# A change to a kernel

A Trainium2 kernel in raw Bass. Each change is traced through the code before it is run; then its result is given, and at the end why.

## The inputs

From the reference program:

~~~python
D_MODEL = 1024
BATCH = 1
SEQ = 1024
DEPTH = 1
D_MIX = D_MODEL
SB_HEAD_DIM = 64
D_SB = D_MIX // 2
SB_HEADS = D_SB // SB_HEAD_DIM
BLOCK_Q = 128
D_LRU = D_MIX // 4
LRU_BLOCKS = 4
LRU_BLOCK = D_LRU // LRU_BLOCKS
LRU_CONV_WIDTH = 4
LRU_C = 8.0
D_CONF = D_MIX // 4
CONF_CONV_WIDTH = 31
D_IN = 3 * D_SB + 2 * D_LRU + 2 * D_CONF
N_GROUPS = 4
EXPERTS_PER_GROUP = 8
N_EXPERTS = N_GROUPS * EXPERTS_PER_GROUP
TOP_K_FINE = 2
D_EXPERT = D_MODEL // 2
MOE_BLOCK = 256
EPS = 1e-6
DEPTH_2 = 2
GRID_W = 64
CTX_LEN = 256
DEEPNORM_ALPHA = (2 * DEPTH_2) ** 0.25
DEEPNORM_BETA = (8 * DEPTH_2) ** -0.25
LN_EPS = 1e-6
N_EVEN = (DEPTH_2 + 1) // 2
N_ODD = DEPTH_2 // 2
GLA_HEADS = 4
GLA_DK = 64
GLA_DV = 128
GLA_QK_W = GLA_HEADS * GLA_DK
GLA_V_W = GLA_HEADS * GLA_DV
GLA_GATE_RANK = 16
GLA_TAU = 16.0
GLA_CHUNK = 64
MLA_HEADS = 8
MLA_NOPE = 64
MLA_ROPE = 32
MLA_V = 64
MLA_Q_RANK = 256
MLA_KV_RANK = 128
MLA_V_W = MLA_HEADS * MLA_V
MLA_SCALE = (MLA_NOPE + MLA_ROPE) ** -0.5
def setup_inputs(seed=0):
    out = dict(first_inputs(seed))
    for name, value in second_inputs(seed + 1).items():
        if name != "x":
            out[name + "_2"] = value
    return out
def setup_inputs(seed=0):
    import zlib
    import numpy as np
    out = dict(_drawn_inputs(seed))
    spreads = {}
    factors = {'k_norm_g': 2.785,
     'lru_ba': 8.0,
     'lru_bx': 6.201,
     'conf_ln_b': 4.255,
     'conf_pw_b': 2.903,
     'ctx_2': 8.0,
     'c_ctx_2': 4.153,
     'ada_b_2': 5.148,
     'gla_b_2': 8.0,
     'gla_norm_g_2': 8.0,
     'mla_q_norm_g_2': 8.0,
     'mla_w_uq_2': 6.905,
     'mla_kv_norm_g_2': 8.0,
     'sgu_b_2': 4.841}
    for name, (base, spread) in spreads.items():
        noise = np.random.default_rng([zlib.crc32(name.encode()), seed]).standard_normal(out[name].shape)
        drawn = base * np.exp(spread * noise) if base else spread * noise
        out[name] = jnp.asarray(drawn.astype(out[name].dtype))
    for name, factor in factors.items():
        out[name] = (out[name] * factor).astype(out[name].dtype)
    return out
~~~

## The kernel

This version passes the check below. Parts that the changes do not touch are left out, as marked.

~~~python
from contextlib import ExitStack
import concourse.bass as bass
from concourse import mybir
F32 = mybir.dt.float32
F32R = mybir.dt.float32r
I32 = mybir.dt.int32
U32 = mybir.dt.uint32
ALU = mybir.AluOpType
ACT = mybir.ActivationFunctionType
AX = mybir.AxisListType.X
ADD, SUB, MUL, MAX, MIN = ALU.add, ALU.subtract, ALU.mult, ALU.max, ALU.min
EPS = 1e-6
class Signal:
    settled = False
    def __init__(self, sem, step):
        self.sem, self.step, self.n, self.count = sem, step, 0, {}
    def up(self, *key):
        self.n += self.step
        assert not Signal.settled or self.count[key] == self.n, (self.sem, key)
        self.count[key] = self.n
        return self.sem, self.step
    def at(self, *key):
        return self.sem, self.count[key] if Signal.settled else self.count.get(key, 0)
class Later:
    def __init__(self, base, stage):
        self.base, self.stage = base, stage
    def up(self, *key):
        return self.base.up(self.stage, *key)
    def at(self, *key):
        return self.base.at(self.stage, *key)
# ... lines 31 to 39 left out
class On:
    def __init__(self, e):
        self.e, self.had = e, {}
    def wait_ge(self, sem, value):
        if value > self.had.get(id(sem), 0):
            self.had[id(sem)] = value
            self.e.wait_ge(sem, value)
# ... lines 47 to 49 left out
class Ring:
    def __init__(self, banks):
        self.banks, self.bank, self.before, self.empty = banks, {}, {}, {}
        self.start()
    def start(self):
        self.at, self.held = {}, {}
    def take(self, key, order):
        n = self.at.get(order, 0)
        self.at[order] = n + 1
        return self.take_bank(key, order[n % len(order)])
    def take_bank(self, key, b):
        self.bank[key] = b
        self.before[key] = self.held.get(b)
        self.held[b] = key
        return self.banks[b]
    def ps(self, *key):
        return self.banks[self.bank[key]]
# ... lines 67 to 70 left out
class Two:
    def __init__(self, hi, lo):
        self.hi, self.lo = hi, lo
T = 1024
NT = 8
# ... lines 76 to 86 left out
def constants():
# ... lines 88 to 91 left out
    parts = {
# ... lines 93 to 124 left out
def build(nc, A, out):
    constants_at = {}
    at = 0
# ... lines 128 to 134 left out
    with ctx:
# ... lines 136 to 140 left out
        PB = Ring([PSM[:, i, :] for i in range(8)])
        banks = PB.banks
# ... lines 143 to 176 left out
        def mm3(p, o, l, r, c, ls, rs, first, last):
            mm(p, o, l.hi[c][:, ls], r.hi[c][:, rs], first, False)
            mm(p, o, l.hi[c][:, ls], r.lo[c][:, rs], False, False)
            return mm(p, o, l.lo[c][:, ls], r.hi[c][:, rs], False, last)
        ALL = (0, 1, 2, 3, 4, 5, 6, 7)
        def take(p, *key, order=ALL):
            ps = PB.take(key, order)
            for count in PB.emptied(*key):
                p.wait_ge(*count)
            return ps
        def take_bank(p, b, *key):
            ps = PB.take_bank(key, b)
            for count in PB.emptied(*key):
                p.wait_ge(*count)
            return ps
# ... lines 192 to 205 left out
        class Pieces:
            def __init__(self, name, pieces, loads):
                self.pieces, self.loads = pieces, loads
                self.hi_done, self.lo_done = sig(name + "_hi"), sig(name + "_lo")
                self.prior, self.free = {}, {}
                slot = {}
                for i, (kb, _, _, _) in enumerate(pieces):
                    self.prior[i] = slot.get(kb)
                    slot[kb] = i
                self.name = name
                self.two = [self.rows(*x) for x in pieces]
            def rows(self, kb, srcs, R, n):
                w = R // 2 * n
                hi, lo = [], []
                for q in range(2):
                    h, l = self.halves(kb, w, q)
                    for r in range(R // 2):
                        hi.append(h[:, r * n:r * n + n])
                        lo.append(l[:, r * n:r * n + n])
                return Two(hi, lo)
# ... lines 226 to 232 left out
            def fetch(self, p, i, *first, found=None):
# ... lines 234 to 238 left out
                for j, (src, o, m) in enumerate(srcs):
                    p.e.dma_start(mem(self.raw(i), [R, n])[:, :, o:o + m], found if src is None else src
                                  ).then_inc(*self.loads[kb].up(self.name, i, j))
# ... lines 242 to 249 left out
            def split_scalar(self, p, i):
                kb, _, R, n = self.pieces[i]
                w = R // 2 * n
                p.wait_ge(*self.landed(i))
                for q in range(2):
                    h, _ = self.halves(kb, w, q)
                    p.e.activation(h, mem(self.raw(i), [R * n])[:, w * q:w * q + w], ACT.Copy).then_inc(*self.hi_done.up(i, q))
            def split_vector(self, p, i):
                kb, _, R, n = self.pieces[i]
                w = R // 2 * n
                p.wait_ge(*self.landed(i))
                for q in range(2):
                    h, l = self.halves(kb, w, q)
                    p.wait_ge(*self.hi_done.at(i, q))
                    p.e.tensor_tensor(l, mem(self.raw(i), [R * n])[:, w * q:w * q + w], h.bitcast(F32), SUB
                                      ).then_inc(*self.lo_done.up(i, q))
# ... lines 266 to 272 left out
        def proj3(p, key, w, col, src, t0, m=128, n=512, order=ALL):
            ps = take(p, *key, order=order)
            for c in range(8):
                last = mm3(p, ps[0:m, 0:n], w, src, c, slice(col, col + m), slice(t0, t0 + n), c == 0, c == 7)
# ... lines 277 to 283 left out
        def bn_row(p, s, i, src, arrived=None):
            if arrived is not None:
                p.wait_ge(*arrived)
            b = bnb[:, 12 * (i % 2):12 * (i % 2) + 12]
            p.e.bn_stats(b[:, 0:6], src[:, 0:512])
# ... lines 289 to 296 stand in the diff
            def all_there(self):
                return self.dve.at("lo", (self.n + self.g - 1) // self.g - 1, self.last)
# ... lines 299 to 305 stand in the diff
                    p.wait_ge(*self.pe.at(j // self.g, self.last))
            def stats_vector(self, p, arrived, q=None):
                for i in self.part(q):
                    for count in arrived(i):
                        p.wait_ge(*count)
                    bn_row(p, self.dve, i, self.get(i))
                self.mean_square_vector(p, q)
            def mean_square_vector(self, p, q=None):
                a, b = self.part(q)[0], self.part(q)[-1] + 1
                p.wait_ge(*self.dve.at("mv", b - 1))
                if not self.center:
                    p.then(p.e.tensor_tensor(sq8[:, a:b], mvv[:, a:b, 0], mvv[:, a:b, 0], MUL), self.dve, "sq", q)
                    p.e.tensor_tensor(sq8[:, a:b], sq8[:, a:b], mvv[:, a:b, 1], ADD).then_inc(*self.dve.up("ms", q))
            def stats_scalar(self, p, q=None):
                a, b = self.part(q)[0], self.part(q)[-1] + 1
                if not self.center:
                    p.wait_ge(*self.dve.at("ms", q))
                    src = sq8[:, a:b]
                else:
                    p.wait_ge(*self.dve.at("mv", b - 1))
                    src = mvv[:, a:b, 1]
                rsqrt(p, rs8[:, a:b], src, 1, self.act, "rs", q).then_inc(*self.act.up("rs", q))
            def center_vector(self, p, q=None):
                a, b = self.part(q)[0], self.part(q)[-1] + 1
                p.wait_ge(*self.act.at("rs", q))
                p.e.scalar_tensor_tensor(nb8[:, a:b], mvv[:, a:b, 0], -1.0, rs8[:, a:b], MUL, MUL).then_inc(*self.dve.up("nb", q))
            def norm_vector(self, p, q=None):
# ... lines 333 to 339 stand in the diff
                    else:
                        o = p.e.tensor_scalar(self.tmp[i], self.get(i), rs8[:, i:i + 1], None, MUL)
                    o.then_inc(*self.dve.up("norm", i))
            def norm_scalar(self, p, q=None):
# ... lines 344 to 350 stand in the diff
                    else:
                        o = p.e.activation(self.tmp[i], self.get(i), ACT.Copy, scale=rs8[:, i:i + 1])
                    o.then_inc(*self.act.up("norm", i))
# ... lines 354 to 356 left out
            def turn_tensor(self, p, half=None, cs=range(8), order=ALL):
                for q, c, m in self.blocks(half, cs):
                    ps = take(p, self.name, q, c, order=order)
                    for j in range(m):
                        i = self.g * q + j
                        p.wait_ge(*(self.dve if i % 2 else self.act).at("norm", i))
                        last = p.e.transpose(ps[:, 128 * j:128 * j + 128], self.tmp[i][:, c::8], cst("ident"))
                    last.then_inc(*self.pe.up(q, c))
            def split_scalar(self, p, half=None, cs=range(8)):
                for q, c, m in self.blocks(half, cs):
                    s_ = slice(128 * self.g * q, 128 * self.g * q + 128 * m)
                    src, h = PB.ps(self.name, q, c)[:, 0:128 * m], self.dst.hi[c][:, s_]
                    p.wait_ge(*self.pe.at(q, c))
# ... lines 370 to 376 stand in the diff
                                   self.act, "mod", q, c)
                        o = p.e.activation(h, src, ACT.Copy)
                    o.then_inc(*self.act.up("hi", q, c))
            def mod_vector(self, p, q, c, m):
                src = PB.ps(self.name, q, c)[:, 0:128 * m]
                p.wait_ge(*self.pe.at(q, c))
                p.e.tensor_scalar(src, src, self.scale[:, c:c + 1], self.shift[:, c:c + 1], MUL, ADD).then_inc(*self.dve.up("mod", q, c))
            def split_vector(self, p, half=None, cs=range(8)):
                p.wait_ge(*self.dve.at("norm", self.part(half)[-1] // 2 * 2 + 1 if self.n > 1 else 0))
# ... lines 386 to 392 stand in the diff
                        o = p.e.scalar_tensor_tensor(l, src, self.scale[:, c:c + 1], h.bitcast(F32), MUL, SUB)
                    else:
                        o = p.e.tensor_tensor(l, src, h.bitcast(F32), SUB)
                    o.then_inc(*self.dve.up("lo", q, c))
                    PB.frees((self.name, q, c), self.dve.at("lo", q, c))
        consts_in, columns_in, gates_in, g1_in = load("consts_in"), load("columns_in"), load("gates_in"), load("g1_in")
        x_in = [load(f"x{i}_in") for i in range(NT)]
        pro_pe, pro_act, pro_dve, pro_pool = sig("pro_pe"), sig("pro_act"), sig("pro_dve"), sig("pro_pool")
        g1, gq, gk = small(8), small(1), small(1)
        rows = mem(150, [256])
# ... lines 403 to 418 left out
        def prologue_pool(p):
# ... lines 420 to 423 left out
            p.e.dma_start(rows[0:31, :], A["conf_dw_w"][0]).then_inc(*columns_in.up("dw"))
            for r, nm in enumerate(("conf_dw_b", "conf_ln_g", "conf_ln_b", "conf_pw_b")):
                p.e.dma_start(rows[31 + r:32 + r, :], A[nm]).then_inc(*columns_in.up(nm))
            p.e.dma_start(rows[35:39, :], A["lru_conv_w"][0]).then_inc(*columns_in.up("cw"))
            for r, nm in enumerate(("lru_conv_b", "lru_ba", "lru_bx", "lru_lambda")):
                p.e.dma_start(rows[39 + r:40 + r, :], A[nm]).then_inc(*columns_in.up(nm))
            p.e.dma_start(rows[43:47, :], A["out_norm_g"][0].rearrange("(m n) -> m n", m=4)).then_inc(*columns_in.up("all"))
# ... lines 431 to 437 left out
        def rows_tensor(p):
# ... lines 439 to 442 left out
            last.then_inc(*pro_pe.up("rows"))
        def rows_vector(p):
            p.wait_ge(*pro_pe.at("rows"))
            p.e.tensor_copy(ct, PB.ps("rows")[:, 0:94]).then_inc(*pro_dve.up("ct"))
# ... lines 447 to 675 left out
        def lru_scalar(p):
# ... lines 677 to 682 left out
            for j in range(2):
# ... lines 684 to 700 left out
                p.e.activation(LA, LA, ACT.Exp, scale=la8[:, j:j + 1]).then_inc(*lru_act.up("a", j))
                yield
                for half in range(2):
# ... lines 704 to 707 left out
                    p.e.activation(t, t, ACT.Ln, scale=2.0).then_inc(*lru_act.up("2t", j, half))
# ... lines 709 to 711 left out
                p.e.activation(LT, LT, ACT.Exp, scale=0.5).then_inc(*lru_act.up("root", j))
# ... lines 713 to 840 left out
        def conf_pool(p):
            p.wait_ge(*pro_pe.at("rows"))
# ... lines 843 to 846 left out
        DV, DVD = mem(96, [NT, 512]), mem(TB, [NT, 512])
# ... lines 848 to 937 left out
        def weighted_tensor(p, s):
# ... lines 939 to 946 left out
            for kb in range(2 * g + 2):
                parts = [(DV, 0, 256)] if kb < 2 * g else [(DVD, 0, 128), (DV, 128, 128)] if kb == 2 * g else [(DVD, 128, 128)]
# ... lines 949 to 1166 left out
        def w_out_vector(p):
# ... lines 1168 to 1176 left out
            for i in range(NT):
                p.wait_ge(*x_in[i].at("again"))
                for q in range(2):
                    s_ = slice(512 * q, 512 * q + 512)
                    p.wait_ge(*wo_pe.at(i, q))
                    p.e.tensor_tensor(X[:, i, s_], PB.ps("wo", i, q), X[:, i, s_], ADD).then_inc(*wo_dve.up("x", i, q))
# ... lines 1183 to 1444 left out
            p.then(p.e.tensor_tensor(o, o, iota, ADD), rt_dve, "at", *key)
            p.then(p.e.tensor_reduce(idx, o, AX, MIN), rt_dve, "first", *key)
# ... lines 1447 to 1451 left out
        def router_vector(p):
# ... lines 1453 to 1518 left out
            for i in range(4):
                s_ = slice(4 * i, 4 * i + 4)
                e.tensor_tensor(SL[:, s_, :], cst("iota").unsqueeze(1).broadcast_to([128, 4, 128]),
                                SLOT[:, s_].unsqueeze(2).broadcast_to([128, 4, 128]), ALU.is_equal).then_inc(*rt_dve.up("in slot", i))
# ... lines 1523 to 1545 left out
            p.then(e.tensor_reduce(SPARE, RIVAL, AX, ADD), rt_dve, "order")
            e.tensor_copy(ORDER, SPARE[:, HEADS:32]).then_inc(*rt_dve.up("experts in order"))
        def table_vector(p):
# ... lines 1549 to 1556 left out
            p.e.tensor_copy(TROW, ROW).then_inc(*rt_dve.up("rows"))
# ... lines 1558 to 1630 left out
        def experts_sync(p):
            first = {0: [ada_pe.at(9), h2_rest_out.at(7), n2_pe.at("t", 1, 7)], 1: [ada_pe.at(10)], 2: [ada_pe.at(11)], 3: [ada_pe.at(8)], 4: [n2_pe.at("logits", 1)], 5: [n2_pe.at("logits", 1), ada_out.at(3)], 6: [ada_pe.at(7)]}
            whose = {r: r for r in range(HEADS)}
            for i in range(len(pieces)):
# ... lines 1635 to 1644 left out
                if i == len(pieces) // 2:
                    p.wait_ge(*rt_dve.at("rows"))
# ... lines 1647 to 1657 left out
        def scatter(p, n):
            k = n % 2
            p.wait_ge(*rt_dve.at("rows"))
# ... lines 1661 to 1691 left out
        def turn_tensor(p, n):
            k = n % 2
            p.wait_ge(*rows_in[k].at(n))
            for q in range(2):
                ps = take_bank(p, q, "x", n, q)
                for c in range(4):
                    last = p.e.transpose(ps[:, 128 * c:128 * c + 128], XGB[k][:, 4 * q + c::8], cst("ident"))
                last.then_inc(*moe_pe.up("x", n, q))
# ... lines 1700 to 1752 left out
        def ahead(mine):
# ... lines 1754 to 1894 left out
        def overflow_sync(p):
            for b in range(NOV):
# ... lines 1897 to 1899 left out
                for v, (nm, c, n) in enumerate((GW, UW, DW)):
                    p.e.dma_start(OVW[v], A[nm][0, bass.ds(expert, 1)].rearrange("a (p c) n -> p (a c) n", c=c)
                                  if not isinstance(p.e, Still) else None).then_inc(*ov_w[v].up(b))
# ... lines 1903 to 1956 left out
        def overflow_scalar(p):
            for b in range(NOV):
# ... lines 1959 to 1962 left out
                p.e.activation(SGB[k], banks[2], ACT.Silu).then_inc(*ov_act.up("silu", b))
# ... lines 1964 to 1966 left out
                p.e.activation(HTB[k], banks[4].rearrange("p (a b) -> p a b", a=4), ACT.Copy).then_inc(*ov_act.up("h", b))
# ... lines 1968 to 1970 left out
                p.e.activation(YBE[k][:, 512:1024], banks[6], ACT.Copy).then_inc(*ov_act.up("y", b))
        def overflow_vector(p):
            for b in range(NOV):
# ... lines 1974 to 1984 left out
                p.e.tensor_tensor(HDB[k], banks[3], SGB[k], MUL).then_inc(*ov_dve.up("hd", b))
# ... lines 1986 to 1988 left out
                p.e.tensor_copy(YBE[k][:, 0:512], banks[5]).then_inc(*ov_dve.up("y", b))
# ... lines 1990 to 2025 left out
        LK, GG = mem(142, [1280]), mem(147, [4, 1024])
# ... lines 2027 to 2073 left out
        def context_stats_vector(p):
            nC.stats_vector(p, lambda i: [ctx_in.at()])
            p.wait_ge(*mods_in.at("l1", 1))
            for key in SCL:
                p.e.tensor_scalar(SCL[key], SCL[key], 1.0, None, ADD).then_inc(*ev_dve.up("scale", key))
        def context_norm_scalar(p):
# ... lines 2080 to 2082 left out
            p.wait_ge(*ev_dve.at("scale", "l1"))
        def context_vector(p):
            p.wait_ge(*ev_dve.at("scale", "l1"))
# ... lines 2086 to 2156 left out
        def by_channels(p, who, name, j, m, ctx_too, beside, steps=1):
            for src, nrm, t0, o, n in tiles(name, ctx_too):
                ps, dst = PB.ps(name, j, o)[0:m, 0:n], even_dst(name, j, o, n)
# ... lines 2160 to 2172 left out
        def values_by_chunks(p, tiles_, w, nrm, group, order, then=None):
# ... lines 2174 to 2286 left out
        STG = [mem(96, [512]), mem(98, [512])]
# ... lines 2288 to 2356 left out
        def fill_scalar(p):
            for n in range(2 * len(FILLS) + 2):
                if n and n % 2 == 0:
# ... lines 2360 to 2362 left out
                    if name == "gg":
# ... lines 2364 to 2367 left out
                        dst = GG[:, j, o - 256:o + 256]
                    else:
                        if f >= 10:
                            p.wait_ge(*mg_out[f % 2].at(f - 2))
                        dst = STG[f % 2]
                    p.e.activation(dst, PB.ps(name, j, o), ACT.Copy).then_inc(*ev_act.up(name, j, o))
# ... lines 2374 to 2452 left out
        def factors_scalar(p, u):
# ... lines 2454 to 2458 left out
            p.e.activation(QM, E1[:, 256:1280], ACT.Exp, scale=1.0 / 16).then_inc(*gl_act.up("qm", u))
            p.wait_ge(*gl_act.at("qm", u))
            p.e.activation(KM, E1[:, 256:1280], ACT.Exp, scale=-1.0 / 16).then_inc(*gl_act.up("km", u))
        def keys_scalar(p, u):
            p.wait_ge(*gl_dve.at("kd", u, 0))
            p.wait_ge(*gl_dve.at("kd", u, 1))
            p.e.activation(KD, KD, ACT.Exp, scale=1.0 / 16).then_inc(*gl_act.up("kd", u))
        def queries_scalar(p, u):
# ... lines 2467 to 2472 left out
            p.e.activation(QE, GB[:, 256:1280], ACT.Exp, scale=1.0 / 16).then_inc(*gl_act.up("qe", u))
# ... lines 2474 to 2477 left out
        def differences_vector(p, u):
            k = u % 2
            end, ce = ((63, 255), (0, 0))[k]
# ... lines 2481 to 2942 left out
        STEPS = [(hp, half, i) for hp in range(4) for half in range(2) for i in range(10)]
# ... lines 2944 to 3086 left out
        HI_Y = {60: 0, 61: 1, 62: 2, 63: 3, 64: 4, 65: 5, 67: 6}
        HI_W = {69: 0, 71: 1}
# ... lines 3089 to 3126 left out
        def sums_tensor(p, t):
# ... lines 3128 to 3131 left out
            end = t == len(STEPS) - 1
            p.wait_ge(*ml_pool.at(t - 1 if end else t))
# ... lines 3134 to 3139 left out
        def latent_scalar(p):
            p.wait_ge(*up_pe.at("mv", 9))
            for t in range(len(STEPS) + 6):
                if t < 80:
                    for hd in range(2):
# ... lines 3145 to 3148 left out
                        p.e.activation(PT[t % 4][:, hd, :], PB.ps("s", t, hd), ACT.Exp, scale=SCALE).then_inc(*ml_act.up("e", t, hd))
# ... lines 3150 to 3154 left out
                if 0 <= t - 5 < 80 and STEPS[t - 5][2] == 9:
# ... lines 3156 to 3161 left out
                    p.e.activation(RSUM, RSUM, ACT.Exp, scale=-1.0).then_inc(*ml_act.up("r", hp, half))
# ... lines 3163 to 3175 left out
        def latent_pool(p):
            up_done(p)
            for t, (hp, half, i) in enumerate(STEPS[:-1]):
                if i % 5:
# ... lines 3180 to 3184 left out
                    if i % 5 == 1:
                        if g == 15:
                            p.wait_ge(*ml_dve.at("y", 2, 1))
                        elif g >= 2:
# ... lines 3189 to 3191 left out
                        p.wait_ge(*ml_pool.at(t - 1))
                        a = sums
# ... lines 3194 to 3201 stand in the diff
                self.pe, self.act, self.dve, self.pool = sig(name + "_pe"), sig(name + "_act"), sig(name + "_dve"), sig(name + "_pool")
                self.w_in = [load(name + f"_w{n}_in") for n in range(len(loads))]
                self.rows_in = [load(name + "_gate_in"), load(name + "_ln_g_in"), load(name + "_ln_b_in")]
            def weights_sync(self, p, order=(0, 1)):
                for q in order:
                    a, b = self.loads[q]
                    p.e.dma_start(self.W[:, a:b, :], self.wv[:, a:b, :]).then_inc(*self.w_in[q].up())
            def weights_there(self, p, j):
                for (a, b), arrived in zip(self.loads, self.w_in):
# ... lines 3211 to 3218 left out
            def hi_y(self, p, j):
                p.e.activation(self.parts[0].hi[j], self.tile(j), ACT.Copy).then_inc(*self.act.up("y", j))
            def hi_w(self, p, j):
                self.weights_there(p, j)
                p.e.activation(self.parts[1].hi[j], self.W[:, j, :], ACT.Copy).then_inc(*self.act.up("w", j))
# ... lines 3224 to 3232 left out
            def split_scalar(self, p):
                self.before(p)
                for j in range(8):
                    if j not in self.made[0]:
                        self.hi_y(p, j)
                for j in range(8):
                    if j not in self.made[1]:
                        self.hi_w(p, j)
            def split_vector(self, p):
                self.before(p)
                for j in range(8):
                    if j not in self.made[0]:
                        self.lo_y(p, j)
# ... lines 3246 to 3258 stand in the diff
                                last = mm3(p, ps[:, :], y, w, j, slice(128 * i, 128 * i + 128), slice(512 * q, 512 * q + 512),
# ... lines 3260 to 3265 stand in the diff
                    rsqrt(p, rs8[:, i:i + 1], mvv[:, i, 1:2], 1, self.act, i).then_inc(*self.act.up("r", i))
                    p.wait_ge(*self.dve.at("nb", i))
                    p.wait_ge(*self.act.at("r", i))
                    for s_ in self.columns(i):
                        p.e.activation(self.x(i)[:, s_], self.x(i)[:, s_], ACT.Identity, scale=rs8[:, i:i + 1], bias=nb8[:, i:i + 1]
                                       ).then_inc(*self.act.up("x", i, s_.start))
                    beside(i)
            def columns(self, i):
                return [slice(0, 512), slice(512, 1024)] if i == NT - 1 else [slice(0, 1024)]
            def vector(self, p, beside=lambda i: None):
                self.before(p)
                p.wait_ge(*self.rows_in[0].at())
                for i in range(NT):
                    p.wait_ge(*self.arrived(i))
                    for q in range(2):
                        s_ = slice(512 * q, 512 * q + 512)
# ... lines 3282 to 3284 left out
                        p.then(p.e.tensor_tensor(self.tmps[q], PB.ps("post", self.layer, i, q), self.G[:, s_], MUL), self.dve, "t", i, q)
                        PB.frees(("post", self.layer, i, q), self.dve.at("t", i, q))
                        p.e.scalar_tensor_tensor(self.x(i)[:, s_], self.x(i)[:, s_], float(4 ** 0.25), self.tmps[q], MUL, ADD
                                                 ).then_inc(*self.dve.up("x", i, q))
                    p.wait_ge(*self.dve.at("x", i, 1))
                    bn_row(p, self.dve, i, self.x(i))
# ... lines 3291 to 3299 stand in the diff
                    p.e.tensor_tensor(x, x, self.P2[:, s_], ADD).then_inc(*s.up("rows", i, s_.start))
            def pool_rows(self, p):
                for q in range(1, 3):
# ... lines 3303 to 3317 stand in the diff
            p.wait_ge(*ml_pe.at("sum", 79))
            gla_done(p)
        post0 = Post("post0", 0, "even_w_out_2", mem(48, [8, 1024]), (112, 116, 122), [mem(163, [512]), mem(165, [512])],
# ... lines 3321 to 3328 stand in the diff
        FA = [mem(186 + 2 * j, [511]) for j in range(2)]
        ALT, FALT, A256, E512 = mem(182, [4, 2]), mem(182.25, [2, 4]), mem(182.75, [4]), mem(183, [4])
# ... lines 3331 to 3333 left out
        x3d = nc.dram_tensor("x3d", [NT, 128, D], F32).ap()
        dft = [A["k_dft"][part].rearrange("(t p) k -> p t k", p=128) for part in range(2)]
        WD = Pieces("odd_w", wide(OS[0], OS[1], w_d, 1536) +
                    [piece(OS[(i + 2) % 3], w_d, c) for i, c in enumerate((0, 256, 1024, 1280, 2048, 2304, 512, 768))] +
                    [(OS[(part + 10) % 3], [(dft[part], 0, 256)], 4, 256) for part in range(2)], slot_in)
        DFC, SGUB, SGW, SGT = mem(192, [256]), mem(193, [512]), mem(195, [4, 128]), mem(197, [4, 128])
        SGX = [mem(176, [512]), mem(178, [512])]
# ... lines 3341 to 3364 stand in the diff
            p.e.dma_start(SGUB, A["sgu_b_2"].rearrange("a g t -> a (g t)").broadcast_to([128, 512])).then_inc(*sgub_in.up())
            p.e.dma_start(SGW, A["sgu_w_2"][0].rearrange("g t s -> t g s")).then_inc(*sgw_in.up())
            for i in range(2, 12):
                WD.fetch(p, i)
# ... lines 3369 to 3371 left out
            for i in range(NT):
                p.wait_ge(*x_in[i].at("kept again"))
                p.e.dma_start(post1.x(i), x3d[i]).then_inc(*x_in[i].up("x3"))
                if i == 0:
# ... lines 3376 to 3382 stand in the diff
                        p.wait_ge(*WD.lo_done.at(c // 4, c // 2 % 2))
                    p.wait_ge(*nO.dve.at("lo", half, c))
                    for i in range(4 * half, 4 * half + 4):
                        ps = PB.ps("v", 1, i) if c else take(p, "v", 1, i, order=VALUE)
# ... lines 3387 to 3395 stand in the diff
                last = p.e.transpose(ps[:, 128 * g_:128 * g_ + 128], SGW[:, g_, :], cst("ident"))
            last.then_inc(*od_pe.up("sgw"))
            for i in range(2):
                WD.frees(i, od_pe.at("v", 7))
            for n, (name, j0) in enumerate(CHANNELS):
                p.wait_ge(*WD.lo_done.at(2 + n, 1))
                for j, half in JH:
                    proj3(p, (name, j0 + j, half), WD.two[2 + n], 128 * j, HO, 512 * half).then_inc(*od_pe.up(name, j0 + j, half))
                WD.frees(2 + n, od_pe.at(name, j0 + 1, 1))
# ... lines 3405 to 3408 left out
            for i in range(4):
                for part, F in enumerate((FE, FO)):
# ... lines 3411 to 3414 left out
                    last.then_inc(*od_pe.up("ab", i, part))
# ... lines 3416 to 3418 left out
            for g_ in range(4):
                for part in range(2):
                    ps = take(p, "dft", g_, part)
                    p.wait_ge(*WD.lo_done.at(10 + part, 1))
                    for i in range(4):
                        n, s_ = 2 * i + part, slice(256 * (i // 2), 256 * (i // 2) + 256)
                        last = mm3(p, ps[:, s_], Two([AB.hi[n]], [AB.lo[n]]), Two([WD.two[10 + part].hi[i]], [WD.two[10 + part].lo[i]]), 0,
                                   slice(128 * g_, 128 * g_ + 128), slice(0, 256), i % 2 == 0, i % 2 == 1)
                    last.then_inc(*od_pe.up("dft", g_, part))
            for part in range(2):
                WD.frees(10 + part, od_pe.at("dft", 3, part))
        def spatial_tensor(p):
            p.wait_ge(*od_dve.at("vn"))
            p.wait_ge(*od_act.at("sgt"))
            for g_ in range(4):
                for half in range(2):
                    ps = take(p, "sv", g_, half)
                    for q in range(4):
                        i = 4 * half + q
# ... lines 3438 to 3450 stand in the diff
                    nO.split_scalar(p, 1, range(4, 8))
                p.wait_ge(*od_pe.at("v", i))
                p.e.activation(VT[:, i, :], PB.ps("v", 1, i), ACT.Gelu).then_inc(*od_act.up("v", i))
                PB.frees(("v", 1, i), od_act.at("v", i))
                if i == 3:
                    WD.split_scalar(p, 2)
# ... lines 3457 to 3459 left out
            for n, (name, j0) in enumerate(CHANNELS):
# ... lines 3461 to 3463 left out
                for j, half in JH:
                    if name != "f":
# ... lines 3466 to 3469 left out
                        dst = UT[:, j0 + j, half_of(half)] if name == "u" else FGT[:, j0 + j, half_of(half)] if name == "fg" else SGX[k % 2]
# ... lines 3471 to 3483 left out
            for i in range(4):
                for part in range(2):
                    p.wait_ge(*od_pe.at("ab", i, part))
                    p.e.activation(AB.hi[2 * i + part], PB.ps("ab", i, part), ACT.Copy).then_inc(*od_act.up("ab", i, part))
# ... lines 3488 to 3491 left out
            for g_ in range(4):
                p.wait_ge(*od_dve.at("yf", g_))
                if g_ == 3:
                    p.wait_ge(*od_pe.at("dft", 3, 1))
# ... lines 3496 to 3536 stand in the diff
            WD.split_vector(p, 2)
# ... lines 3538 to 3543 left out
            for n, (name, j0) in enumerate(CHANNELS):
# ... lines 3545 to 3551 left out
                for j, half in JH:
                    k = 2 * (j0 + j) + half
                    if name == "f" and half:
                        p.wait_ge(*od_pe.at("f", j0 + j, 1))
                        ahead, back = PB.ps("f", j0 + j, 0)[:, 1:512], PB.ps("f", j0 + j, 1)[:, 511:0:-1]
                        p.e.tensor_copy(FE[:, j0 + j, 0:1], PB.ps("f", j0 + j, 0)[:, 0:1])
                        p.e.tensor_copy(E512[:, j0 + j:j0 + j + 1], PB.ps("f", j0 + j, 1)[:, 0:1])
                        p.e.tensor_copy(FA[j], ahead).then_inc(*od_dve.up("fc", j0 + j))
# ... lines 3560 to 3585 left out
            for i in range(4):
                for part in range(2):
                    p.wait_ge(*od_act.at("ab", i, part))
                    p.e.tensor_tensor(AB.lo[2 * i + part], PB.ps("ab", i, part), AB.hi[2 * i + part].bitcast(F32), SUB
                                      ).then_inc(*od_dve.up("ab", i, part))
# ... lines 3591 to 3603 left out
        def fold_vector(p):
            for n, F in enumerate((FE, FO)):
                ahead, back = F[:, :, 1:256], F[:, :, 511:256:-1]
# ... lines 3607 to 3614 left out
                p.then(p.e.tensor_tensor(ahead, ahead, back, (ADD, SUB)[n]), od_dve, "ahead", n)
# ... lines 3616 to 3657 left out
        def out_sync(p):
            for i in range(NT):
                for s_ in post1.columns(i):
                    p.wait_ge(*post1.done(i, s_))
                    p.e.dma_start(od[:, i, s_], post1.x(i)[:, s_]).then_inc(*out_done.up(i, s_.start))
# ... lines 3663 to 3684 left out
        def tensor(e):
# ... lines 3686 to 3697 left out
            overflow(p, "tensor", overflow_tensor)
            even_tensor(p, latents_tensor(p))
# ... lines 3700 to 3706 stand in the diff
            p = On(e)
            norm1_scalar(p)
# ... lines 3709 to 3791 left out
~~~

## The check

Each version is built for the chip and then run in the instruction-level simulator with its race detector on. The run must end, and the outputs must be finite and agree with the reference within bounds. A version can fail by a data race, a semaphore race, a deadlock, NaN or inf, wrong values, a read of memory that it has not written, or a refusal by the build. The simulator fills memory that was never written with NaN and refuses most reads of bytes that still belong to an earlier tile.

## Change 1, to the kernel above

~~~diff
--- before.py
+++ after.py
@@ -289,8 +289,8 @@
             p.then(p.e.bn_stats(b[:, 6:12], src[:, 512:1024]), s, "bn", i)
             p.e.bn_aggr(mvv[:, i, :], b).then_inc(*s.up("mv", i))
         class Turned:
-            def __init__(self, name, n, get, center, dst, scale, shift, at=range(112, 144, 4), g=4, last=7, mods=1):
-                self.g, self.last, self.mods, self.at = g, last, mods, list(at)
+            def __init__(self, name, n, get, center, dst, scale, shift, at=range(112, 144, 4), g=4, last=7, mods=1, by_scalar=()):
+                self.g, self.last, self.mods, self.at, self.by_scalar = g, last, mods, list(at), by_scalar
                 self.n, self.get, self.center, self.dst, self.scale, self.shift, self.name = n, get, center, dst, scale, shift, name
                 self.tmp = [mem(at[i], [D]) for i in range(n)]
                 self.pe, self.act, self.dve = sig(name + "_turned"), sig(name + "_act"), sig(name + "_dve")
@@ -299,7 +299,11 @@
             def half_there(self, q):
                 return self.dve.at("lo", q, 7)
             def part(self, q):
+                if isinstance(q, tuple):
+                    return q
                 return range(self.n) if q is None else range(self.g * q, min(self.g * q + self.g, self.n))
+            def by_vector(self, q, c):
+                return c % 2 and self.mods and (q, c) not in self.by_scalar
             def place_free(self, p, i):
                 j = self.at.index(self.at[i])
                 if j < i:
@@ -333,7 +337,7 @@
                 if self.center:
                     p.wait_ge(*self.dve.at("nb", q))
                 p.wait_ge(*self.act.at("rs", q))
-                for i in self.part(q)[1::2]:
+                for i in [i for i in self.part(q) if i % 2]:
                     self.place_free(p, i)
                     if self.center:
                         o = p.e.tensor_scalar(self.tmp[i], self.get(i), rs8[:, i:i + 1], nb8[:, i:i + 1], MUL, ADD)
@@ -344,7 +348,7 @@
                 if self.center:
                     p.wait_ge(*self.dve.at("nb", q))
                 p.wait_ge(*self.act.at("rs", q))
-                for i in self.part(q)[0::2]:
+                for i in [i for i in self.part(q) if i % 2 == 0]:
                     self.place_free(p, i)
                     if self.center:
                         o = p.e.activation(self.tmp[i], self.get(i), ACT.Identity, scale=rs8[:, i:i + 1], bias=nb8[:, i:i + 1])
@@ -370,7 +374,7 @@
                     if self.shift is None:
                         o = p.e.activation(h, src, ACT.Copy, scale=self.scale[:, c:c + 1])
                     else:
-                        if c % 2 and self.mods:
+                        if self.by_vector(q, c):
                             p.wait_ge(*self.dve.at("mod", q, c))
                         else:
                             p.then(p.e.activation(src, src, ACT.Identity, scale=self.scale[:, c:c + 1], bias=self.shift[:, c:c + 1]),
@@ -386,7 +390,7 @@
                 for q, c, m in self.blocks(half, cs):
                     s_ = slice(128 * self.g * q, 128 * self.g * q + 128 * m)
                     src, h, l = PB.ps(self.name, q, c)[:, 0:128 * m], self.dst.hi[c][:, s_], self.dst.lo[c][:, s_]
-                    if self.shift is not None and c % 2 and self.mods:
+                    if self.shift is not None and self.by_vector(q, c):
                         self.mod_vector(p, q, c, m)
                     p.wait_ge(*self.act.at("hi", q, c))
                     if self.shift is None:
@@ -3194,8 +3198,8 @@
                     p.e.tensor_tensor(sums, a, PT[t % 4], ADD).then_inc(*ml_pool.up(t))
         class Post:
             def __init__(self, name, layer, w_dram, W, at, tmps, tile, arrived, before, parts, x=lambda i: X[:, i, :],
-                         loads=((0, 4), (4, 8)), made=((), ())):
-                self.parts, self.x, self.loads, self.made = parts, x, loads, made
+                         loads=((0, 4), (4, 8)), made=((), ()), shared=False):
+                self.parts, self.x, self.loads, self.made, self.shared = parts, x, loads, made, shared
                 self.layer, self.W, self.tmps, self.tile, self.arrived, self.before = layer, W, tmps, tile, arrived, before
                 self.wv = A[w_dram][0].rearrange("(j p) n -> p j n", p=128)
                 self.G, self.P1, self.P2 = [mem(kb, [1024]) for kb in at]
@@ -3246,13 +3250,13 @@
                 for j in range(8):
                     if j not in self.made[1]:
                         self.lo_w(p, j)
-            def tensor3(self, p, order=(tuple(range(8)),), lead=0):
+            def tensor3(self, p, order=(tuple(range(8)),), lead=0, end=NT, banks=ALL):
                 y, w = self.parts
                 both = sum(order, ())
-                for tiles_, groups in ((range(lead), order), (range(lead, NT), (both,))):
+                for tiles_, groups in ((range(lead), order), (range(lead, end), (both,))):
                     for i, n, js in [(i, 0, groups[0]) for i in tiles_] + [(i, 1, groups[1]) for i in tiles_ if len(groups) == 2]:
                         for q in range(2):
-                            ps = PB.ps("post", self.layer, i, q) if n else take(p, "post", self.layer, i, q)
+                            ps = PB.ps("post", self.layer, i, q) if n else take(p, "post", self.layer, i, q, order=banks)
                             for j in js:
                                 p.wait_ge(*self.dve.at("y", j))
                                 p.wait_ge(*self.dve.at("w", j))
@@ -3260,6 +3264,20 @@
                                            j == both[0], j == both[-1])
                             if n == len(groups) - 1:
                                 last.then_inc(*self.pe.up(i, q))
+            def rounds3(self, p, tiles_, groups, banks, amid):
+                y, w = self.parts
+                for n, js in enumerate(groups):
+                    for k, i in enumerate(tiles_):
+                        for q in range(2):
+                            ps = PB.ps("post", self.layer, i, q) if n else take_bank(p, banks[2 * k + q], "post", self.layer, i, q)
+                            for j in js:
+                                last = mm3(p, ps[:, :], y, w, j, slice(128 * i, 128 * i + 128), slice(512 * q, 512 * q + 512),
+                                           j == groups[0][0], j == groups[-1][-1])
+                            if n:
+                                last.then_inc(*self.pe.up(i, q))
+                    if n == 0:
+                        last.then_inc(*self.pe.up("first round"))
+                        amid(p)
             def scalar(self, p, beside=lambda i: None):
                 for i in range(NT):
                     p.wait_ge(*self.dve.at("mv", i))
@@ -3291,9 +3309,10 @@
                     p.wait_ge(*self.act.at("r", i))
                     p.e.scalar_tensor_tensor(nb8[:, i:i + 1], mvv[:, i, 0:1], -1.0, rs8[:, i:i + 1], MUL, MUL).then_inc(*self.dve.up("nb", i))
                     beside(i)
-                self.last_rows(p)
-            def rows(self, p, s, i):
-                for s_ in self.columns(i):
+                if not self.shared:
+                    self.last_rows(p)
+            def rows(self, p, s, i, columns=None):
+                for s_ in columns or self.columns(i):
                     x = self.x(i)[:, s_]
                     p.wait_ge(*self.act.at("x", i, s_.start))
                     p.then(p.e.tensor_tensor(x, x, self.P1[:, s_], MUL), s, "g", i, s_.start)
@@ -3303,15 +3322,17 @@
                     p.wait_ge(*self.rows_in[q].at())
                 for i in range(NT - 1):
                     self.rows(p, self.pool, i)
+                if self.shared:
+                    self.rows(p, self.pool, NT - 1, self.columns(NT - 1)[:1])
             def last_rows(self, p):
                 for q in range(1, 3):
                     p.wait_ge(*self.rows_in[q].at())
-                self.rows(p, self.dve, NT - 1)
+                self.rows(p, self.dve, NT - 1, self.columns(NT - 1)[self.shared:])
             def done(self, i, s_):
-                return (self.pool if i < NT - 1 else self.dve).at("rows", i, s_.start)
-            def all_done(self, p):
-                p.wait_ge(*self.done(NT - 2, slice(0, 1024)))
-                p.wait_ge(*self.done(NT - 1, slice(512, 1024)))
+                return (self.pool if i < NT - 1 or self.shared and s_.start == 0 else self.dve).at("rows", i, s_.start)
+            def row_done(self, p, i):
+                for s_ in self.columns(i):
+                    p.wait_ge(*self.done(i, s_))
         def latent_done(p):
             p.wait_ge(*ml_dve.at("y", 3, 1))
             p.wait_ge(*ml_pe.at("pv", 79))
@@ -3321,8 +3342,8 @@
                      lambda j: YG[:, j, :] if j < 4 else YM[:, j - 4, :], lambda i: x_in[i].at("x2"), latent_done,
                      (Two([rounded(80 + 4 * j, 1024) for j in range(8)], [rounded(147 + 4 * j if j < 4 else 16 + 4 * j, 1024) for j in range(8)]),
                       Two([rounded(kb, 1024) for kb in (176, 180, 126, 130, 134, 138, 167, 171)], [rounded(48 + 4 * j, 1024) for j in range(8)])),
-                     loads=((0, 4), (4, 6), (6, 8)), made=(tuple(HI_Y.values()), tuple(HI_W.values())))
-        OS = (64, 80, 96)
+                     loads=((0, 4), (4, 6), (6, 8)), made=(tuple(HI_Y.values()), tuple(HI_W.values())), shared=True)
+        OS = (64, 96, 80)
         FGT, UT, VT = mem(128, [4, 1024]), mem(144, [4, 1024]), mem(160, [8, 512])
         FT = FGT
         FE, FO = mem(112, [4, 512]), mem(120, [4, 512])
@@ -3341,24 +3362,21 @@
         VST, VMV, VR, VN = mem(184, [32, 6]), mem(185, [32, 2]), mem(185.5, [32]), mem(185.75, [32])
         HO, AB = two_rows(32, 0, T), two_rows(32, 48, 512)
         nO = Turned("odd_norm", NT, lambda i: X[:, i, :], True, HO, SCL["l1"], SH["l1"],
-                    at=(184, 188, 192, 196, 128, 132, 136, 140))
-        TURN, VALUE = (0, 1), (4, 5, 6, 7, 2, 3)
+                    at=(184, 188, 192, 196, 128, 132, 136, 140), by_scalar=[(0, c) for c in (1, 3, 5, 7)])
+        AHEAD, LATE, TURN, VALUE = (0, 1, 2, 3), (4, 5, 6, 7), (4, 5), (0, 1, 2, 3, 6, 7)
         dfc_in, sgub_in, sgw_in = load("dfc_in"), load("sgub_in"), load("sgw_in")
         od_pe, od_act, od_dve = [Later(x, "odd") for x in (ml_pe, ml_act, ml_dve)]
         JH = [(j, half) for j in range(2) for half in range(2)]
         CHANNELS = [("f", 0), ("f", 2), ("u", 0), ("u", 2), ("gate", 0), ("gate", 2), ("fg", 0), ("fg", 2)]
         def half_of(t):
             return slice(512 * t, 512 * t + 512)
-        def post0_done(p):
-            p.wait_ge(*post0.pe.at(7, 1))
-            post0.all_done(p)
         def odd_sync(p):
             for i in range(NT):
                 if i == 6:
-                    p.wait_ge(*post0.pe.at(7, 1))
+                    p.wait_ge(*post0.pe.at("first round"))
                     for k in range(2):
                         WD.fetch(p, k)
-                p.wait_ge(*post0.done(i, post0.columns(i)[-1]))
+                post0.row_done(p, i)
                 p.e.dma_start(x3d[i], X[:, i, :]).then_inc(*x_in[i].up("kept again"))
             p.wait_ge(*nO.pe.at(0, 7))
             p.e.dma_start(DFC, A["k_small"][:, NC - 256:NC]).then_inc(*dfc_in.up())
@@ -3376,7 +3394,6 @@
                     post1.rows_sync(p)
         def odd_tensor(p):
             w = joined(WD.two[0], WD.two[1])
-            nO.turn_tensor(p, 0, range(4), order=TURN)
             for half in range(2):
                 for c in range(8):
                     if half == 0 and c % 2 == 0:
@@ -3387,9 +3404,9 @@
                         last = mm3(p, ps[:, :], HO, w, c, slice(128 * i, 128 * i + 128), slice(0, 512), c == 0, c == 7)
                         if c == 7:
                             last.then_inc(*od_pe.up("v", i))
-                    ahead = half + (c + 4) // 8
-                    if ahead < 2:
-                        nO.turn_tensor(p, ahead, range((c + 4) % 8, (c + 4) % 8 + 1), order=TURN)
+                    ahead = c + 4 if half == 0 and c < 4 else c + 2
+                    if half + ahead // 8 < 2 and (half or c not in (4, 5)):
+                        nO.turn_tensor(p, half + ahead // 8, range(ahead % 8, ahead % 8 + 1), order=TURN)
             ps = take(p, "sgw", order=TURN)
             p.wait_ge(*sgw_in.at())
             for g_ in range(4):
@@ -3438,13 +3455,11 @@
                         last = mm(p, ps[:, 128 * q:128 * q + 128], VT[:, i, 128 * g_:128 * g_ + 128], SGT[:, g_, :], True, True)
                     last.then_inc(*od_pe.up("sv", g_, half))
         def odd_scalar(p):
-            nO.split_scalar(p, 0, range(1, 2))
-            WD.split_scalar(p, 0)
-            nO.split_scalar(p, 0, range(2, 4))
-            nO.stats_scalar(p, 1)
-            WD.split_scalar(p, 1)
-            nO.norm_scalar(p, 1)
-            nO.split_scalar(p, 0, range(4, 8))
+            nO.split_scalar(p, 0, range(6, 7))
+            nO.stats_scalar(p, (6,))
+            nO.norm_scalar(p, (6,))
+            nO.split_scalar(p, 0, range(7, 8))
+            nO.stats_scalar(p, (7,))
             nO.split_scalar(p, 1, range(4))
             for i in range(8):
                 if i == 4:
@@ -3496,41 +3511,57 @@
                 post1.hi_y(p, g_)
         def beside_post0_scalar(p):
             def beside(i):
-                if i == 5:
+                if i == 4:
                     nO.stats_scalar(p, 0)
+                    nO.norm_scalar(p, 0)
+                elif i == 5:
+                    nO.split_scalar(p, 0, range(2))
+                    WD.split_scalar(p, 0)
+                    nO.split_scalar(p, 0, range(2, 4))
+                    WD.split_scalar(p, 1)
+                    nO.stats_scalar(p, (4, 5))
                 elif i == 6:
-                    nO.norm_scalar(p, 0)
-                    nO.split_scalar(p, 0, range(1))
+                    p.wait_ge(*post0.pe.at(7, 1))
+                    nO.norm_scalar(p, (4, 5))
+                    nO.split_scalar(p, 0, range(4, 6))
             return beside
         def beside_post0_vector(p):
             def beside(i):
-                if i >= 2:
-                    odd_row_vector(p, i - 2)
-                if i == 6:
+                if i in (1, 2, 3, 4, 5):
+                    odd_row_vector(p, i - 1)
+                if i == 4:
                     nO.center_vector(p, 0)
                     nO.norm_vector(p, 0)
-                elif i == 7:
+                elif i == 5:
+                    odd_lo_vector(p, 0, 2)
+                    odd_row_vector(p, 5)
+                    WD.split_vector(p, 0)
+                elif i == 6:
+                    odd_lo_vector(p, 2, 4)
+                    WD.split_vector(p, 1)
                     p.wait_ge(*post0.pe.at(7, 1))
-                    odd_lo_vector(p, 0, 2)
-                    WD.split_vector(p, 0)
-                    odd_lo_vector(p, 2, 4)
+                    nO.center_vector(p, (4, 5))
+                    nO.norm_vector(p, (4, 5))
+                    odd_lo_vector(p, 4, 5)
             return beside
         def odd_row_vector(p, i):
-            p.wait_ge(*post0.done(i, post0.columns(i)[-1]))
+            post0.row_done(p, i)
             bn_row(p, nO.dve, i, X[:, i, :])
         def odd_lo_vector(p, c0, c1):
             for c in range(c0, c1):
                 p.wait_ge(*x_in[c].at("kept again"))
+                p.wait_ge(*(nO.dve if c % 2 else nO.act).at("norm", c))
                 nO.split_vector(p, 0, range(c, c + 1))
         def odd_vector(p):
-            post0_done(p)
-            for i in (6, 7):
-                odd_row_vector(p, i)
-            WD.split_vector(p, 1)
-            nO.center_vector(p, 1)
-            nO.norm_vector(p, 1)
-            p.wait_ge(*nO.act.at("norm", 6))
-            odd_lo_vector(p, 4, 8)
+            odd_lo_vector(p, 5, 6)
+            odd_row_vector(p, 6)
+            post0.last_rows(p)
+            nO.center_vector(p, (6,))
+            odd_row_vector(p, 7)
+            odd_lo_vector(p, 6, 7)
+            nO.center_vector(p, (7,))
+            nO.norm_vector(p, (7,))
+            odd_lo_vector(p, 7, 8)
             nO.split_vector(p, 1)
             p.wait_ge(*nO.pe.at(1, 7))
             p.then(p.e.memset(FO[:, :, 0:1], 0.0), od_dve, "fo0")
@@ -3700,7 +3731,8 @@
             gla_tensor(p)
             up_tensor(p)
             latent_tensor(p)
-            post0.tensor3(p)
+            post0.tensor3(p, end=6, banks=AHEAD)
+            post0.rounds3(p, (6, 7), ((4, 5, 6, 7), (0, 1, 2, 3)), LATE, lambda p: nO.turn_tensor(p, 0, range(4), order=AHEAD))
             odd_tensor(p)
             post1.tensor3(p, ((4, 5, 6, 7), (0, 1, 2, 3)), 3)
         def scalar(e):
~~~

### Trace

1. The hunks, in order.
   - `Turned`: a `by_scalar` list, tuple arguments in `part`, a `by_vector` test, and parity by row in `norm_vector` and `norm_scalar`. `split_scalar` and `split_vector` use `by_vector`.
   - `Post`: a `shared` flag, `end` and `banks` in `tensor3`, new `rounds3` with signal "first round", the last row's left half moved to Pool, and `row_done` in place of `all_done`.
   - `post0`: `shared=True`. `OS` becomes (64, 96, 80).
   - `nO`: `by_scalar` for (0, 1), (0, 3), (0, 5), (0, 7). Bank orders are AHEAD 0-3, LATE 4-7, TURN 4-5, VALUE 0, 1, 2, 3, 6, 7.
   - `odd_sync`: fetches weights at "first round" and waits row by row.
   - `odd_tensor`: the first turns move into `rounds3`, and the turn distance changes.
   - `odd_scalar`, `beside_post0_*`, `odd_lo_vector`, `odd_vector`: work is reordered. `tensor` calls `rounds3`.

2. `Turned` with tuples. `stats_scalar(p, (6,))` gives a = 6, b = 7, waits "mv" 6 and raises "rs" under (6,). `center_vector(p, (6,))` waits that key and raises "nb" (6,), which `norm_scalar(p, (6,))` waits for. The pairs (4, 5) and (7,) match the same way. For half 0, odd c is modulated by ScalarE with `p.then`, and `split_vector` skips `mod_vector` for the same blocks. The two sides agree.

3. SBUF at "first round". Groups (4,5,6,7) read y.hi at 96-112, y.lo at 32-48, w.hi at 134-142 and 167-175, and w.lo at 64-80. The Trainium skill's TensorE page states that matmuls complete in program order, so the increment on the round's last matmul covers them. Weight pieces 0 and 1 then land at 64 and 96, which are free. HO.hi for c = 0..3 is 32-48, also free. HO.hi from c = 4 is 48-64, still w.lo of j 0..3, and `beside(6)` on ScalarE waits `post0.pe.at(7, 1)` before it. The temporaries of rows 4 and up at 128-144 overlap w.hi 2..5; both ScalarE and VectorE wait on (7, 1) first. Closed.

4. HO.lo against X. HO.lo[c] lies over X row c. `odd_lo_vector` waits "kept again" c and now "norm" c, and bn_stats on that row is earlier on VectorE. Rows 5, 6 and 7 are handled in `odd_vector` with the same waits. Closed.

5. Row 7 of `post0`. With `shared`, Pool takes `columns(7)[:1]` = 0..511 and VectorE takes `columns(7)[True:]` = 512..1023. `done` returns Pool's signal for start 0 and VectorE's for 512, and `row_done(7)` waits both. Operands are SBUF, legal for Pool. Closed.

6. Does the `post0` phase hang? Tiles 0..5 make 12 takes over AHEAD, so the four turns in `amid` reuse the banks of tiles 4 and 5, freed at "t" (5, 1). That increment precedes VectorE's `beside(5)`. Norms 0..3 come from `beside(4)`, whose "rs" and "nb" exchange is ordered on both sides. `odd_sync` fetches before waiting on row 6, and `odd_lo` for c < 6 needs only rows 0..5 kept. TURN bank 4 for c = 4 waits "t" (6, 0), then c = 6 waits lo (0, 4), and c = 7 waits lo (0, 5). VectorE reaches each of these. No cycle here.

7. `odd_tensor` by hand, half 0. The line is `ahead = c + 4 if half == 0 and c < 4 else c + 2`.
   - c = 0: four takes for v 0..3, then turn (0, 4).
   - c = 1, 2, 3: turns (0, 5), (0, 6), (0, 7).
   - c = 4, 5: excluded by `c not in (4, 5)`.
   - c = 6: ahead 8, turn (1, 0).
   - c = 7: ahead 9, turn (1, 1), and "v" 0..3 are raised.
   
   So at the end of half 0 only (1, 0) and (1, 1) have been turned. The old line gave (1, 0) to (1, 3) by that point.

8. Half 1, c = 0. The PE waits lo (1, 0), which VectorE raises from `nO.split_vector(p, 1)` once hi (1, 0) exists; reachable. Then i = 4..7 each take from VALUE at c = 0. VALUE has six entries and there are eight takes in total, so i = 6 and i = 7 reuse the banks of i = 0 and i = 1 whatever the starting offset. On a fresh count these are banks 0, 1, 2, 3, 6, 7, 0, 1. `take_bank` sets `before` for ("v", 1, 6) to ("v", 1, 0), and `take` waits its `emptied` counts. The freeing line is `PB.frees(("v", 1, i), od_act.at("v", i))`, so the PE must wait for ScalarE's "v" 0.

9. Can ScalarE raise "v" 0 by then? `odd_scalar` issues `nO.split_scalar(p, 1, range(4))` before `for i in range(8)`, whose body holds the Gelu that raises "v". That split waits `self.pe.at(q, c)` for (1, 0), (1, 1), (1, 2), (1, 3). The turn of (1, 2) stands on the PE in half 1 at c = 0, where ahead = 2, after the whole `for i` loop. That loop contains the take for i = 6.

10. Could something break this circle? ScalarE's stream is FIFO by the skill's PSUM page, so the Gelu for v 0 cannot pass the waiting split. The PE cannot issue turn (1, 2) ahead of its blocked wait. `On.wait_ge` skips a wait only for a value already waited on that semaphore, and no earlier PE wait can cover "v" 0, since it is ScalarE's later increment. No other taker uses VALUE's banks between v 0 and v 6: TURN uses 4 and 5 only. The lines of `odd_tensor` from the `half` loop through the turn are all visible, as are those of `odd_scalar` up to the Gelu. The body of `emptied` is left out, but its use in `take` and the matching `frees` fix its meaning. The circle stands: PE waits "v" 0, ScalarE waits turn (1, 2), and turn (1, 2) sits behind the PE's wait.

11. Weighing. Steps 2 to 6 turn up no race or misplaced read, and uses of the swapped `OS` slots by later left-out lines cannot be judged. The circle of step 9 is met on every schedule, with no dependence on timing. The forecast is that the kernel stops in the odd layer with TensorE and ScalarE waiting on each other.

Verdict before the run: it deadlocks (chance of passing: 4 in 100).

### Result

The version deadlocked.

~~~text
DeadlockException: Deadlock detected!
simulate(): machine quiescent with 52 timeline(s) still parked — deadlock:
  core 0 I-14109: parked on SemWait { wait: SyncWait { sync_type: semaphore, id: 240, ant_name: Some("odd_norm_turned"), wait_mode: sem_ge_imm, wait_value: Some(11), wait_reg: None }, receive_overhead_ns: 8 }
  core 0 I-17505: parked on SemWait { wait: SyncWait { sync_type: semaphore, id: 241, ant_name: Some("odd_norm_act"), wait_mode: sem_ge_imm, wait_value: Some(33), wait_reg: None }, receive_overhead_ns: 7 }
[cut]
~~~

## Trying a fix

Steps 7 to 9 found this circle. The first parked wait, "odd_norm_turned" at 11, is eight turns of half 0 plus (1, 0), (1, 1) and (1, 2): ScalarE inside `nO.split_scalar(p, 1, range(4))`. The second, "odd_norm_act" at 33, is likely VectorE waiting hi (1, 2). The list is cut. Gelu 0 and 1 must precede hi (1, 2).

~~~diff
--- before.py
+++ after.py
@@ -3461,6 +3461,8 @@
             nO.split_scalar(p, 0, range(7, 8))
             nO.stats_scalar(p, (7,))
-            nO.split_scalar(p, 1, range(4))
+            nO.split_scalar(p, 1, range(2))
             for i in range(8):
+                if i == 2:
+                    nO.split_scalar(p, 1, range(2, 4))
                 if i == 4:
                     nO.split_scalar(p, 1, range(4, 8))
~~~

The Gelus of v 0 and v 1 need only half 0, so they free the banks for v 6 and v 7. TensorE then reaches turns (1, 2) and (1, 3), whose banks wait only for lo (1, 0) and lo (1, 1). Counts follow the new ScalarE order, and no memory moves. The remaining risk is a later fault hidden behind the stop, above all left-out lines that rely on the old order of `OS`. Chance of passing: 82 in 100.

The patched version passed the check.

The pass confirms that the circle is gone, and the check found no second fault behind it; the patched version was not run on a chip. The patch cures the fault by order alone and keeps every line of the change; the ScalarE split it divides was there before the change. It gives up having `hi` `(1, 2)` and `(1, 3)` ahead of Gelus 0 and 1. The reading of the second wait rests on left-out lines, as its "likely" says.

## Why change 1 failed

An engine that frees a bank must not first wait for work that the taking engine issues after that take. Before the change the turns ran four ahead, so all the turns that `nO.split_scalar(p, 1, range(4))` waits for were issued before the first `VALUE` bank was reused.

The rule comes from the code, with in-order ScalarE from the PSUM page. The same semaphore waits would hang a chip; not run there.

The trace in hindsight. The forecast was right. Steps 7 to 9 decided it, and they hold.

Step 4's "HO.lo[c] lies over X row c" rests on left-out allocation lines. Step 10's reading of `emptied` rests on left-out lines, and both runs fit it. The pass of the patched version supports steps 3 to 6 on the check's schedule, since the patch leaves those lines alone. It also bears on what step 11 left open, the later uses of the swapped `OS` slots: the check found no fault there.

To carry over. When a change shortens how far one engine issues work ahead, or moves a bank's take or the work that frees it, recount at each blocking bank take which items are already issued. Then check that the engine that frees the bank does not first wait for a later one.
